# One modulated block and two further layers over 256 tokens

A Trainium2 kernel in Tile, and a series of changes to it. Each change is traced through the code, then its result is given.

`Net` pushes 256 tokens of width 1024 through one modulated block and two further layers, each a mixing stage, an output projection and a feed-forward stage. `self.plan` lists every weight piece; `weight` takes them strictly in that order, and each piece is loaded into a `raw` or `raw0` tile and, unless it is planned with `split` False as the `ada_w` pieces are, split by ACT and DVE into a rounded `whi` and a remainder `wlo`. Matmuls add the three products hi·hi, hi·lo and lo·hi in PSUM, with `acc` holding two banks per token tile. `wout` and `ff` finish token tile 0 first and defer the last blocks of tile 1 behind `issue_after(last)`, so their weights stay live meanwhile. Data order comes from tracked tile accesses, and the number of slots per tag bounds how many pieces can be live.

## The inputs

The reference program's inputs, by name, type and shape:

~~~text
x: float32 [1, 256, 1024]
c: float32 [1, 1024]
ada_w: float32 [1, 1024, 6144]
ada_b: float32 [1, 6144]
norm_mix_w: float32 [1, 1024]
norm_mlp_w: float32 [1, 1024]
w_in: float32 [1, 1024, 3624]
hg_lb_logits: float32 [1, 512]
hg_onorm_w: float32 [1, 512]
cv_w: float32 [1, 31, 256]
cv_b: float32 [1, 256]
cv_ln_w: float32 [1, 256]
cv_ln_b: float32 [1, 256]
w_out: float32 [1, 1024, 1024]
mlp_w1: float32 [1, 1024, 4096]
mlp_w2: float32 [1, 4096, 1024]
final_norm_w: float32 [1024]
p_2: float32 [2, 1, 256, 256]
a_w_in_2: float32 [1, 1024, 2080]
a_q_norm_2: float32 [1, 256]
a_w_uq_2: float32 [1, 256, 768]
a_kv_norm_2: float32 [1, 256]
a_w_ukv_2: float32 [1, 256, 1024]
a_w_out_2: float32 [1, 1024, 1024]
c_w_in_2: float32 [1, 1024, 3088]
c_b_f_2: float32 [1, 16]
c_w_out_2: float32 [1, 1024, 1024]
ffn_w1_2: float32 [2, 1024, 2816]
ffn_w3_2: float32 [2, 1024, 2816]
ffn_w2_2: float32 [2, 2816, 1024]
ln1_g_2: float32 [2, 1024]
ln1_b_2: float32 [2, 1024]
ln2_g_2: float32 [2, 1024]
ln2_b_2: float32 [2, 1024]
ple_w_proj_2: float32 [2, 256, 1024]
ple_w_gate_2: float32 [2, 1024, 1024]
ple_b_gate_2: float32 [2, 1024]
~~~

## The kernel

This version passes the check below. Parts that the changes do not touch are left out, as marked.

~~~python
import math
from contextlib import ExitStack, contextmanager, nullcontext
from itertools import zip_longest
import numpy as np
import concourse.bass as bass
import concourse.tile as tile
from concourse import mybir
from concourse.masks import make_identity
F32 = mybir.dt.float32
F32R = mybir.dt.float32r
U8 = mybir.dt.uint8
AF = mybir.ActivationFunctionType
ALU = mybir.AluOpType
AX = mybir.AxisListType
PSUM = bass.MemoryType.PSUM
P = 128
T = 256
D = 1024
KT = 8
NEG = -1e30
TINY = 1e-30
ALPHA = 4.0 ** 0.25
N_MASK = 7
# ... lines 24 to 36 left out
class Net:
    def __init__(self, ctx, tc, a, out):
        self.ctx, self.tc, self.nc, self.a, self.out = ctx, tc, tc.nc, a, out
        self.const = ctx.enter_context(tc.tile_pool(name="const", bufs=1))
        self.wp = ctx.enter_context(tc.tile_pool(name="wp", bufs=1))
        self.xp = ctx.enter_context(tc.tile_pool(name="xp", bufs=1))
        self.sm = ctx.enter_context(tc.tile_pool(name="sm", bufs=4))
# ... lines 44 to 51 left out
    def nm(self, s):
        self.uid += 1
        return f"{s}_{self.uid}"
    def ps(self, ring="ps"):
        ring = self.rings.get(ring, ring)
        return self.pp.tile([P, 512], F32, tag=ring, name=self.nm(ring), bufs=self.ring_bufs)
    def psum(self, bufs, rings={}):
        self.rings = rings
        return self.tc.tile_pool(name=self.nm("psum"), bufs=bufs, space=PSUM, reuse_waits="tile")
    def side_ps(self):
        return self.ps(self.side_ring)
    def small(self, shape, tag, bufs=4, dt=F32):
        return self.sm.tile(shape, dt, tag=tag, name=self.nm(tag), bufs=bufs)
    SPLITS, RAWS, PARTS, RAWS0, EXTRA = 5, 7, 7, 8, 3
    def mat(self, name, lead):
        m = self.a[name][lead]
        return m[0] if len(m.shape) == 3 else m
    def piece(self, name, lead, r0, r1, c0, c1, split=True):
        self.plan.append((name, lead, r0, r1, c0, c1, split))
    def _load(self, i):
        name, lead, r0, r1, c0, c1, _ = self.plan[i]
        nk, n = (r1 - r0) // P, c1 - c0
        if i < self.start_pieces and name == "ada_w":
            r = self.phase.tile([P, 1024], F32, tag="raw0", name=self.nm("raw0"), bufs=self.RAWS0)[:, :nk * n]
        else:
            r = self.wp.tile([P, 1024], F32, tag="raw", name=self.nm("raw"), bufs=self.RAWS)[:, :nk * n]
# ... lines 78 to 80 left out
    def _split(self, i):
# ... lines 82 to 98 left out
        hi = pool.tile([P, 1024], F32R, tag="whi" + sfx, name=self.nm("whi"), bufs=bufs)[:, :nk * n]
        lo = pool.tile([P, 1024], F32R, tag="wlo" + sfx, name=self.nm("wlo"), bufs=bufs)[:, :nk * n]
        self.split(hi, lo, r)
        self.ready[i] = cols(hi), cols(lo)
    def weight(self, *key):
        i = self.used
        assert self.plan[i][:6] == key, (self.plan[i], key)
        self.used += 1
        self.prefetch(i + 1 + self.ahead)
        return self.ready.pop(i)
    def prefetch(self, n):
        while True:
# ... lines 111 to 116 left out
            else:
                break
    def up_keys(self, name, lead, c0, n=256):
        if n <= P:
            return [(name, lead, 0, D, c0, c0 + n)]
        return [(name, lead, r, r + 512, c0, c0 + n) for r in (0, 512)]
    def down_keys(self, name, lead, r0, n=256, c=D):
        return [(name, lead, r, r + P, 0, c) for r in range(r0, r0 + n, P)]
    def plan_all(self, keys, split=True):
        for k in keys:
            self.piece(*k, split)
    def fetch(self, keys):
        parts = [self.weight(*k) for k in keys]
        return sum((p[0] for p in parts), []), sum((p[1] for p in parts), [])
    def up_w(self, *a, **k):
        return self.fetch(self.up_keys(*a, **k))
    def down_w(self, *a, **k):
        return self.fetch(self.down_keys(*a, **k))
    def split(self, hi, lo, src):
        self.nc.scalar.copy(hi, src)
        self.nc.vector.tensor_tensor(lo, src, hi.bitcast(F32), op=ALU.subtract)
    @staticmethod
    def blocks(x, ks=range(KT)):
        return [x[0][:, k, :] for k in ks], [x[1][:, k, :] for k in ks]
    def ws(self, out, w, cols, x):
        wh, wl = w
        xh, xl = x
        mm = self.nc.tensor.matmul
        n = len(wh)
        for k in range(n):
            mm(out, wh[k][:, cols], xh[k], start=k == 0, stop=False)
            mm(out, wh[k][:, cols], xl[k], start=False, stop=False)
        for k in range(n):
            mm(out, wl[k][:, cols], xh[k], start=False, stop=k == n - 1)
    def as_(self, outs, x, ti, w, colss, st=True, sp=True):
        wh, wl = w
        xh, xl = x
        t = self.tsl(ti)
        mm = self.nc.tensor.matmul
        n = len(wh)
        for k in range(n):
            for s, xx in enumerate((xh, xl)):
                for o, c in zip(outs, colss):
                    mm(o, xx[k][:, t], wh[k][:, c], start=st and k == 0 and s == 0, stop=False)
        for k in range(n):
            for o, c in zip(outs, colss):
                last = mm(o, xh[k][:, t], wl[k][:, c], start=False, stop=sp and k == n - 1)
        return last.ins
    def rstd(self, out, var, eps, scale=1.0):
        nc = self.nc
        t = self.small([P, 1], "rs_t")
        nc.vector.tensor_scalar(t, var, scale, eps, op0=ALU.mult, op1=ALU.add)
        return nc.gpsimd.tensor_tensor(out, t, self.half, op=ALU.pow).ins
    def transpose_half(self, src, h, ring):
        p = self.ps(ring)
        for j in range(4):
            k = 4 * h + j
            self.nc.tensor.transpose(p[:, j * P:(j + 1) * P], src[:, k * P:(k + 1) * P], self.ident)
        return p.rearrange("p (k t) -> p k t", k=4)
    def tsl(self, ti):
        return slice(ti * P, (ti + 1) * P)
    def new_x(self):
        xh = self.xp.tile([P, KT, T], F32R, tag="xh", name=self.nm("xh"), bufs=2)
        xl = self.xp.tile([P, KT, T], F32R, tag="xl", name=self.nm("xl"), bufs=2)
        return xh, xl
    def square_sum(self, y):
        ss = self.small([P, 1], "n_ss")
        junk = self.big("xn", [P, D], bufs=2)
        self.nc.scalar.activation(out=junk, in_=y, func=AF.Square, accum_out=ss)
        return ss
    HALVES = (slice(0, 512), slice(512, D))
    def to_feature(self, src, ti, x, h, ring="ac"):
        ts, ks = self.tsl(ti), slice(4 * h, 4 * h + 4)
        p = self.transpose_half(src, h, ring)
        self.split(x[0][:, ks, ts], x[1][:, ks, ts], p)
    def ln_tile(self, ti, x, g, b):
        nc = self.nc
        y = self.xtok[ti]
        st = self.small([P, 2, 6], "n_st")
        for h in range(2):
            s = self.HALVES[h]
            nc.vector.scalar_tensor_tensor(y[:, s], y[:, s], ALPHA, self.acc[ti][h], op0=ALU.mult, op1=ALU.add)
            nc.vector.bn_stats(st[:, h, :], y[:, s])
        mv = self.small([P, 2], "n_mv")
        nc.vector.bn_aggr(mv, st.rearrange("p a b -> p (a b)"))
        rs = self.small([P, 1], "n_rs")
        self.rstd(rs, mv[:, 1:2], 1e-5)
        for s in self.HALVES:
            nc.vector.scalar_tensor_tensor(y[:, s], y[:, s], mv[:, 0:1], g[:, s], op0=ALU.subtract, op1=ALU.mult)
        for h in range(2):
            s = self.HALVES[h]
            nc.vector.scalar_tensor_tensor(y[:, s], y[:, s], rs, b[:, s], op0=ALU.mult, op1=ALU.add)
            self.to_feature(y, ti, x, h)
# ... lines 210 to 244 left out
    def final_norm_tile(self, ti, x, g):
        rs = self.gated_residual(ti, 1)
        y = self.xtok[ti]
        for h in range(2):
            s = self.HALVES[h]
            self.nc.vector.scalar_tensor_tensor(y[:, s], y[:, s], rs, g[:, s], op0=ALU.mult, op1=ALU.mult)
            self.to_feature(y, ti, x, h)
    def load_vectors(self):
        nc, a = self.nc, self.a
        c = self.const
        self.ident = c.tile([P, P], F32, name="ident")
        make_identity(nc, self.ident)
        self.half = c.tile([P, 1], F32, name="half")
        nc.vector.memset(self.half, -0.5)
        self.ones = c.tile([P, P], F32, name="ones")
        nc.vector.memset(self.ones, 1.0)
        self.eps6 = c.tile([P, 1], F32, name="eps6")
        nc.vector.memset(self.eps6, 1e-6)
        self.sel = c.tile([P, P], F32, name="sel")
        nc.gpsimd.memset(self.sel, 0.0)
        for g in range(4):
            nc.gpsimd.memset(self.sel[32 * g:32 * g + 1, :], 1.0)
        self.zero = self.big("zero", [P, 512], F32R)
        nc.vector.memset(self.zero.bitcast(F32), 0.0)
        with self.tc.issue_after(self.group([("c", 8)], "vecs0", nc.sync)()):
            p = self.ps()
            for i in range(self.WARM):
                nc.tensor.matmul(p, self.zero[:, :P], self.zero, start=i == 0, stop=i == self.WARM - 1)
    def group(self, items, name, queue):
        nc = self.nc
        rows = self.phase.tile([P, P], F32, tag="vrows", name=self.nm("vrows"), bufs=2)
        r = 0
        pos = {}
        for key, n in items:
            ap = self.a[key]
            ap = ap.rearrange("a b -> (a b)") if len(ap.shape) == 2 else ap
            queue.dma_start(out=rows[r:r + n, :], in_=ap.rearrange("(r f) -> r f", f=P))
            pos[key] = r
            r += n
        def finish():
            p = self.ps()
            last = nc.tensor.transpose(p[:, :r], rows[:r, :], self.ident[:r, :r])
            t = self.const.tile([P, r], F32, name=name)
            nc.vector.tensor_copy(t, p[:, :r])
            for key, n in items:
                self.v[key] = t[:, pos[key]:pos[key] + n]
            return last.ins
        return finish
    def more_vectors(self):
        nc, a, c = self.nc, self.a, self.const
        vectors = self.group([("norm_mlp_w", 8), ("hg_onorm_w", 4), ("hg_lb_logits", 4), ("cv_b", 2), ("cv_ln_w", 2),
                              ("cv_ln_b", 2), ("a_q_norm_2", 2), ("a_kv_norm_2", 2)], "vecs2", nc.gpsimd)
        cw = self.phase.tile([P, 256], F32, name="cvrows")
        nc.gpsimd.memset(cw, 0.0)
        for j in range(4):
            n = 8 if j < 3 else 7
            nc.gpsimd.dma_start(out=cw[32 * j:32 * j + n, :], in_=a["cv_w"][0][j::4, :])
        self.rope = c.tile([P, 2, 2, 16], F32, name="rope")
        nc.gpsimd.dma_start(out=self.rope.rearrange("p a b c -> p (a b c)"), in_=a["rope"])
        m32 = self.phase.tile([P, N_MASK * 64], mybir.dt.int32, name="m32")
        nc.gpsimd.dma_start(out=m32, in_=a["masks"])
        self.bf = c.tile([16, 1], F32, name="bf")
        nc.gpsimd.dma_start(out=self.bf, in_=a["c_b_f_2"].rearrange("o f -> f o"))
        yield
        vectors()
        p = self.ps()
        for j in range(4):
            r = slice(32 * j, 32 * j + 32)
            for b in range(8):
                nc.tensor.matmul(p[r, 8 * b:8 * b + 8], cw[32 * j:32 * j + 8, 32 * b:32 * b + 32],
                                 self.ident[32 * j:32 * j + 8, 32 * j:32 * j + 8], start=True, stop=True)
        w4 = self.phase.tile([P, 64, 1], F32, name="cvw4")
        nc.vector.tensor_copy(w4.rearrange("p a b -> p (a b)"), p[:, :64])
        eye = self.phase.tile([P, 1, 32], F32, name="eye")
        for g in range(4):
            r = slice(32 * g, 32 * g + 32)
            nc.vector.tensor_copy(eye[r, 0, :], self.ident[r, r])
        self.cvs = self.xp.tile([P, 64, 32], F32, tag="rows", name="cvs", bufs=1)
        nc.gpsimd.tensor_tensor(self.cvs, eye.to_broadcast([P, 64, 32]), w4.to_broadcast([P, 64, 32]), op=ALU.mult)
        self.mask = c.tile([P, N_MASK, 64], U8, name="masks")
        with self.tc.issue_after(self.last_f):
            nc.vector.tensor_copy(self.mask.rearrange("p a b -> p (a b)"), m32)
        self.mlamask = c.tile([P, 3 * P], F32, name="mlamask")
        nc.gpsimd.memset(self.mlamask, 0.0)
        self.carry = c.tile([P, 3 * P], F32, name="carry")
        nc.gpsimd.memset(self.carry, 1.0)
        for ti in range(2):
            n = P * (ti + 1)
            e = self.COLS[ti].stop
            nc.gpsimd.memset(self.mlamask[0:64, e - 64:e], NEG)
            t = self.carry[:, self.COLS[ti]]
            nc.gpsimd.affine_select(out=t, in_=t, pattern=[[-1, n]], compare_op=ALU.is_gt, fill=0.0,
                                    base=ti * P - 1, channel_multiplier=1)
        self.rep = c.tile([32, P], F32, name="rep")
        for g in range(4):
            nc.vector.tensor_copy(self.rep[:, 32 * g:32 * g + 32], self.ident[:32, :32])
        self.lower_bound()
        yield
# ... lines 343 to 355 left out
    def together(*gens):
        for _ in zip_longest(*gens):
            pass
    def drain(self, left=0):
        while len(self.active) + len(self.sides) > left:
            self.advance()
            if not left:
                self.prefetch(min(self.splitted + 1, self.used + self.PARTS))
    def weave(self, main, steps, depth=2):
        self.depth = depth
        for _ in main:
            self.advance(steps)
    def up_units(self, w, x, p):
        for i in range(2):
            self.ws(p[:, i, :], w, slice(i * P, (i + 1) * P), x)
            if i == 0:
                yield
    def tok_units(self, w, x, p, n=256):
        for ti in range(2):
            self.as_([p[:, ti, :]], x, ti, w, [slice(0, n)])
            if ti == 0:
                yield
    def bank(self, n=256, ring="ps"):
        return self.ps(ring)[:, :2 * n].rearrange("p (c t) -> p c t", c=2)
    def big(self, tag, shape, dt=F32, bufs=1):
        return self.phase.tile(shape, dt, tag=tag, name=self.nm(tag), bufs=bufs)
    def ada(self):
# ... lines 383 to 387 left out
        self.cb = c.tile([P, 8, 32], F32, name="cb")
        nc.vector.tensor_copy(self.cb, ca.unsqueeze(2).to_broadcast([P, 8, 32]))
        self.modc = c.tile([P, 4, 8], F32, name="modc")
    def plan_ada(self, m, q):
        self.plan_all(self.up_keys("ada_w", 0, m * D + q * 256), False)
    def ada_piece(self, m, q):
        nc = self.nc
        w = sum((self.weight(*k) for k in self.up_keys("ada_w", 0, m * D + q * 256)), [])
        p = self.ps()
        for k in range(8):
            g = k % 4
            nc.tensor.matmul(p[32 * g:32 * g + 32, :256], self.cb[:, k, :], w[k], start=k < 4, stop=k >= 4)
        s = self.small([P, 256], "ada_s", bufs=2)
        self.ada_copy = nc.scalar.copy(s, p[:, :256]).ins
        yield
        if m in (2, 5):
            o = self.grow[:, m // 3, q * 256:(q + 1) * 256]
            nc.tensor.matmul(p[:, 256:512], self.sel, s, start=True, stop=True)
            nc.vector.tensor_tensor(o, p[:, 256:512], o, op=ALU.add)
        else:
            for i in range(2):
                nc.tensor.matmul(p[:, 256 + i:257 + i], s[:, i * P:(i + 1) * P], self.sel[:, 0:1], start=True, stop=True)
            o = self.modc[:, {0: 0, 1: 1, 3: 2, 4: 3}[m], 2 * q:2 * q + 2]
            b = 8 * m + 2 * q
            nc.vector.tensor_tensor(o, p[:, 256:258], self.v["ada_b"][:, b:b + 2], op=ALU.add)
            if m in (1, 4):
                nw = self.v["norm_mix_w"] if m == 1 else self.v["norm_mlp_w"]
                nc.vector.scalar_tensor_tensor(o, o, 1.0, nw[:, 2 * q:2 * q + 2], op0=ALU.add, op1=ALU.mult)
    def gate_bias(self, m):
        self.nc.scalar.dma_start(out=self.grow[:, m // 3, :],
                                 in_=self.a["ada_b"][0][m * D:(m + 1) * D].partition_broadcast(P))
    def load_tokens(self):
        self.xtok = []
        for ti in range(2):
            t = self.xp.tile([P, D], F32, tag="xtok", name=self.nm("xtok"), bufs=2)
            self.nc.scalar.dma_start(out=t, in_=self.a["x"][0][self.tsl(ti), :])
            self.xtok.append(t)
    def first_norm(self):
        nc = self.nc
        self.xt1 = self.big("xt", [P, KT, T])
        for ti in range(2):
# ... lines 429 to 433 left out
            for h in range(2):
                nc.scalar.copy(self.xt1[:, 4 * h:4 * h + 4, self.tsl(ti)], self.transpose_half(xn, h, "ac"))
    def modulate(self, x, q):
        nc = self.nc
        xh, xl = x
        for k in (2 * q, 2 * q + 1):
            f = self.big("xf", [P, T], bufs=3)
            self.last_f = nc.vector.tensor_scalar(f, self.xt1[:, k, :], self.modc[:, 1, k:k + 1],
                                                  self.modc[:, 0, k:k + 1], op0=ALU.mult, op1=ALU.add).ins
            self.split(xh[:, k, :], xl[:, k, :], f)
    WARM = 12
    FIRST = [(2816, 296), (512, 512), (0, 512)]
    def plan_start(self):
        for m in (1, 0):
            self.plan_ada(m, 0)
        for q in range(4):
            for i, (c0, n) in enumerate(self.FIRST):
                if i < 2 and q < 3:
                    self.plan_ada(1 - i, q + 1)
                self.piece("w_in", 0, 256 * q, 256 * q + 256, c0, c0 + n)
        self.start_pieces = len(self.plan)
    def start(self):
        nc = self.nc
        z = self.zero
        banks = [[self.pp.tile([P, 512], F32, tag=f"first{i}_{j}", name=f"first{i}_{j}", bufs=1)
                  for j in range(2)] for i in range(3)]
        x = self.new_x()
        self.ahead = 0
        self.together(self.ada_piece(1, 0), self.ada_piece(0, 0))
        self.ahead, first = self.SPLITS, self.ada_copy
        for q in range(4):
            self.modulate(x, q)
            if q == 1:
                more = self.more_vectors()
            if q >= 1 and q < 3:
                with self.tc.issue_after(self.norm_pow):
                    next(more)
            ada = []
            for f, ((c0, n), bk) in enumerate(zip(self.FIRST, banks)):
                self.together(*ada)
                if f < 2 and q < 3:
                    ada = [self.ada_piece(1 - f, q + 1)]
                    with self.tc.issue_after(first) if q == 0 else nullcontext():
                        next(ada[0])
                else:
                    ada = []
                with self.tc.issue_after(first) if q == 0 else nullcontext():
                    wh, wl = self.weight("w_in", 0, 256 * q, 256 * q + 256, c0, c0 + n)
                for u in range(0, n, P):
                    b, half = bk[u // 256], u % 256 // P
                    m = min(P, n - u)
                    o = b[:m, half * T:half * T + T]
                    if q == 0 and half == 0:
                        nc.tensor.matmul(b[:m], z[:, :m], z, start=True, stop=False)
                    last = q == 3 and (half == 1 or m < P)
                    for i in range(2):
                        k = 2 * q + i
                        w = wh[i][:, u:u + m]
                        nc.tensor.matmul(o, w, x[0][:, k, :], start=False, stop=False)
                        nc.tensor.matmul(o, w, x[1][:, k, :], start=False, stop=False)
                        nc.tensor.matmul(o, wl[i][:, u:u + m], x[0][:, k, :], start=False, stop=last and i == 1)
        return x, banks
    HP = 32 + T
# ... lines 497 to 499 left out
    ADAS = [(m, q) for m in (3, 4, 2, 5) for q in range(4)]
    def plan_mix1(self):
        ada = list(self.ADAS)
        for (kind, g, c0), n in zip(self.MIX1, self.ADA1):
            self.plan_all(self.up_keys("w_in", 0, c0))
            for _ in range(n):
                self.plan_ada(*ada.pop(0))
        assert not ada
    def lower_bound(self):
# ... lines 509 to 517 left out
        self.lb = self.const.tile([P, 4], F32, name="lb")
        nc.vector.tensor_tensor(self.lb, lbe, lbe, op=ALU.subtract)
        self.lb1 = self.const.tile([P, 4], F32, name="lb1m")
# ... lines 521 to 598 left out
    def wait_for(self, *keys):
        while not all(k in self.got for k in keys):
            yield
    def convolve(self):
# ... lines 603 to 621 left out
        self.grow = self.xp.tile([P, 2, D], F32, tag="rows", name="grow", bufs=1)
# ... lines 623 to 649 left out
    def hgrn(self, g):
# ... lines 651 to 654 left out
        nc.gpsimd.memset(at, 0.0)
        def level(lv, kt, qt):
            p = self.side_ps()
            for h in range(2):
# ... lines 659 to 704 left out
        nc.scalar.copy(al, p[:, 256:].rearrange("p (h i) -> p h i", h=2))
        yield from self.wait_for(("hi", g), ("hg", g))
        o = q[:, hs, :]
        pv = self.bank(256, self.side_ring)
# ... lines 709 to 729 left out
    def dsa(self):
# ... lines 731 to 734 left out
        for ti in range(2):
# ... lines 736 to 757 left out
            nc.vector.tensor_scalar(sc, sc, -2e38, NEG, op0=ALU.is_gt, op1=ALU.mult)
            nc.gpsimd.affine_select(out=sc, in_=sc, pattern=[[-1, n]], compare_op=ALU.is_ge, fill=NEG,
                                    base=ti * P, channel_multiplier=1)
        yield from self.wait_for(("sv", 0))
        def logits(lg, p, j):
            nc.vector.scalar_tensor_tensor(lg, p, 0.125, mask, op0=ALU.mult, op1=ALU.add)
        for hp in range(2):
            yield from self.pair(lambda j: (sq[64 * j:64 * j + 64, hp, :], sk[64 * j:64 * j + 64, hp, :]), logits,
                                 lambda j, s: sv[:, s, 64 * (2 * hp + j):64 * (2 * hp + j) + 64], mh, ml, 4 + hp)
    COLS = (slice(0, P), slice(P, 3 * P))
    def scores(self, qk):
        p = self.side_ps()
        q, k = qk
        for ti in range(2):
            self.nc.tensor.matmul(p[:, self.COLS[ti]], q[:, self.tsl(ti)], k[:, :P * (ti + 1)], start=True, stop=True)
        return p[:, :3 * P]
    def softmax(self, lg):
        nc = self.nc
        pr = self.big("sm_p", [P, 3 * P], bufs=self.pbufs)
        mx = self.small([P, 2], "sm_m")
        su = self.small([P, 2], "sm_s")
        for ti in range(2):
            c = self.COLS[ti]
            nc.vector.tensor_reduce(mx[:, ti:ti + 1], lg[:, c], axis=AX.X, op=ALU.max, negate=True)
            nc.scalar.activation(out=pr[:, c], in_=lg[:, c], func=AF.Exp, bias=mx[:, ti:ti + 1],
                                 accum_out=su[:, ti:ti + 1])
        rc = self.small([P, 2], "sm_r")
        nc.vector.reciprocal(rc, su)
        for ti in range(2):
            c = self.COLS[ti]
            nc.vector.tensor_scalar(pr[:, c], pr[:, c], rc[:, ti:ti + 1], None, op0=ALU.mult)
        return pr
    def transposed(self, pr):
# ... lines 791 to 796 left out
        return st
    def values(self, sts, v, mh, ml, kt):
        nc = self.nc
        po = self.side_ps()
        o = [po[64 * j:64 * j + 64] for j in range(2)]
        for j in range(2):
            nc.tensor.matmul(o[j][:, 0:P], v(j, 0), sts[j][:, 0:P], start=True, stop=True)
        for j in range(2):
            nc.tensor.matmul(o[j][:, P:T], v(j, 0), sts[j][:, P:2 * P], start=True, stop=False)
        for j in range(2):
            nc.tensor.matmul(o[j][:, P:T], v(j, 1), sts[j][:, 2 * P:3 * P], start=False, stop=True)
        self.split(mh[:, kt, :], ml[:, kt, :], po[:, :T])
    def pair(self, qk, logits, v, mh, ml, kt, probs=None):
        ps = [self.scores(qk(j)) for j in range(2)]
        prs = []
        for j in range(2):
            if probs is None:
                lg = self.big("lg", [P, 3 * P], bufs=2)
                logits(lg, ps[j], j)
                prs.append(self.softmax(lg))
            else:
                prs.append(probs(ps[j]))
        yield
        sts = [self.transposed(pr) for pr in prs]
        yield
        self.values(sts, v, mh, ml, kt)
    def down(self, ti, xs, w, first, last):
        return self.as_(self.acc[ti], xs, ti, w, self.HALVES, st=first, sp=last)
    def new_acc(self):
        self.acc = [[self.ps("ac"), self.ps("ac")] for _ in range(2)]
    LATE = 2, 2
    def finish(self, ti):
        with self.tc.high_priority(offset=400):
            self.finish_tile(ti)
    def wout(self, name, ms, order, extra=None):
        self.new_acc()
        n = len(order)
        late = []
        for i, k in enumerate(order):
            if i == 2 and extra:
                self.extra = extra()
            w = self.down_w(name, 0, k * 256)
            xs = self.blocks(ms, (2 * k, 2 * k + 1))
            last = self.down(0, xs, w, i == 0, i == n - 1)
            if i >= n - self.LATE[0]:
                late.append((xs, w))
            else:
                self.down(1, xs, w, i == 0, False)
        self.finish(0)
        with self.tc.issue_after(last):
            for i, (xs, w) in enumerate(late):
                self.down(1, xs, w, len(late) == n and i == 0, i == len(late) - 1)
        self.finish(1)
    def plan_wout(self, name, order):
        for k in order:
            self.plan_all(self.down_keys(name, 0, k * 256))
    def brows(self, *aps):
        t = self.xp.tile([P, 2, D], F32, tag="rows", name=self.nm("rows"), bufs=1)
        for k, ap in enumerate(aps):
            self.nc.scalar.dma_start(out=t[:, k, :], in_=ap.partition_broadcast(P))
        return [t[:, k, :] for k in range(len(aps))]
    def ff(self, n, up, name, lead):
        pend = []
        for c in range(n + 1):
            if c < n:
                cur = up(c)
            if c > 0:
                if c == 1:
                    self.new_acc()
                w = self.down_w(name, lead, (c - 1) * 256)
                last = self.down(0, prev, w, c == 1, c == n)
                if c > n - self.LATE[1]:
                    pend.append((prev, w))
                else:
                    self.down(1, prev, w, c == 1, False)
            prev = cur
        self.finish(0)
        with self.tc.issue_after(last):
            for i, (h, w) in enumerate(pend):
                self.down(1, h, w, False, i == len(pend) - 1)
        self.finish(1)
    def ff_split(self, t):
        h = self.big("ff_h", [P, 2, T], F32R, bufs=4)
        l = self.big("ff_l", [P, 2, T], F32R, bufs=4)
        self.split(h, l, t)
        return self.blocks((h, l), range(2))
    def up_pair(self, w, x):
        p = self.bank()
        for _ in self.up_units(w, x, p):
            pass
        return p
    def token_first(self, ws, x):
        ps = [self.bank() for _ in ws]
        for ti in range(2):
            for p, w in zip(ps, ws):
                self.as_([p[:, ti, :]], x, ti, w, [slice(0, 256)])
            yield ti, [p[:, ti, :] for p in ps]
# ... lines 894 to 902 left out
    def mlp(self, x):
# ... lines 904 to 911 left out
        first = self.ff_token_first(ts)
        def up(c):
            if c < 2:
                return first[c]
            p = self.up_pair(self.up_w("mlp_w1", 0, c * 256), x)
            r = self.big("ff_r", [P, 2, T], bufs=2)
            nc.scalar.activation(out=r, in_=p, func=AF.Relu)
            nc.vector.tensor_mul(r, r, p)
            return self.ff_split(r)
        self.ff(16, up, "mlp_w2", 0)
    def plan_mlp(self):
        for c in range(2):
            self.plan_all(self.up_keys("mlp_w1", 0, c * 256))
        for c in range(17):
            if 2 <= c < 16:
                self.plan_all(self.up_keys("mlp_w1", 0, c * 256))
            if c > 0:
                self.plan_all(self.down_keys("mlp_w2", 0, (c - 1) * 256))
    def swiglu(self, x, i):
        nc = self.nc
        x = self.blocks(x)
        ws = [self.up_w(n, i, 0) for n in ("ffn_w1_2", "ffn_w3_2")]
        t = self.big("ff_r", [P, 2, T], bufs=2)
        for ti, (p1, p3) in self.token_first(ws, x):
            nc.scalar.activation(out=t[:, ti, :], in_=p1, func=AF.Silu)
            nc.vector.tensor_mul(t[:, ti, :], t[:, ti, :], p3)
        first = self.ff_token_first([t])
        def up(c):
            if c == 0:
                return first[0]
            p1 = self.up_pair(self.up_w("ffn_w1_2", i, c * 256), x)
            r = self.big("ff_r", [P, 2, T], bufs=2)
            nc.scalar.activation(out=r, in_=p1, func=AF.Silu)
            p3 = self.up_pair(self.up_w("ffn_w3_2", i, c * 256), x)
            nc.vector.tensor_mul(r, r, p3)
            return self.ff_split(r)
        self.ff(11, up, "ffn_w2_2", i)
    def plan_swiglu(self, i):
        for c in range(12):
            if c < 11:
                for n in ("ffn_w1_2", "ffn_w3_2"):
                    self.plan_all(self.up_keys(n, i, c * 256))
            if c > 0:
                self.plan_all(self.down_keys("ffn_w2_2", i, (c - 1) * 256))
    MIX2 = [("sbv", 0, 1568), ("cq", 0, 0), ("kv", 0, 256), ("kr", 0, 512), ("sbq", 0, 544), ("sbk", 0, 1056),
            ("uq", 0, 0), ("sbq", 1, 800), ("ukv", 0, 0), ("sbk", 1, 1312), ("sbv", 1, 1824)]
    def plan_mix2(self):
        for kind, g, c0 in self.MIX2:
            if kind == "uq":
                self.plan_all(self.down_keys("a_w_uq_2", 0, 0, c=768))
            elif kind == "ukv":
                self.plan_all(self.down_keys("a_w_ukv_2", 0, 0))
            else:
                self.plan_all(self.up_keys("a_w_in_2", 0, c0, 32 if kind == "kr" else 256))
# ... lines 966 to 972 left out
    def latent(self, cn, gain, tag):
# ... lines 974 to 984 left out
        return self.blocks((ch, cl), range(2))
    def rotate(self, dst, src, hn):
        nc = self.nc
        sh = [P, hn, 16]
# ... lines 989 to 1000 left out
    def mix2(self, x):
# ... lines 1002 to 1004 left out
        W = "a_w_in_2"
# ... lines 1006 to 1018 left out
        for kind, g, c0 in self.MIX2[2:]:
# ... lines 1020 to 1078 left out
            yield
    def mla_pair(self, hp, qt, ktk, va, mh, ml):
        nc, big = self.nc, self.big
        sc = 96.0 ** -0.5
# ... lines 1083 to 1091 left out
        yield
        def logits(lg, p, j):
            nc.vector.scalar_tensor_tensor(lg, p, sc, self.mlamask, op0=ALU.mult, op1=ALU.add)
        yield from self.pair(lambda j: (hT[j][:, 0, :], hT[j][:, 1, :]), logits, lambda j, s: va[:, s, 2 * hp + j, :],
                             mh, ml, hp)
    def sb_pair(self, hp, sq, sk, sv, mh, ml):
        nc, big = self.nc, self.big
        def probs(z):
# ... lines 1100 to 1115 left out
    def plan_mix3(self):
        W = "c_w_in_2"
        for g in range(2):
            self.plan_all(self.up_keys(W, 0, 2048 + 256 * g))
        self.plan_all(self.up_keys(W, 0, 3072, 16))
        for g in range(4):
            for b in (0, 1024) + ((2048,) if g > 1 else ()):
                self.plan_all(self.up_keys(W, 0, b + 256 * g))
    def mix3(self, x):
        nc, big = self.nc, self.big
        W = "c_w_in_2"
# ... lines 1127 to 1139 left out
        nc.scalar.activation(out=e, in_=u, func=AF.Abs)
        nc.scalar.activation(out=e, in_=e, func=AF.Exp, scale=-1.0)
        nc.scalar.activation(out=e, in_=e, func=AF.Ln, bias=1.0)
        nc.vector.scalar_tensor_tensor(u, u, 0.0, e, op0=ALU.min, op1=ALU.subtract)
        dc = big("fx_d", [16, T])
        nc.vector.memset(e, 1.0)
        nc.vector.tensor_tensor_scan(dc, e, u, 0.0, op0=ALU.mult, op1=ALU.add)
        dtok = big("fx_dt", [P, 2, 16])
        nd = big("fx_nd", [P, 16, T])
        def decays():
            p = self.ps("ac")
            for ti in range(2):
                nc.tensor.transpose(p[:, 16 * ti:16 * ti + 16], dc[:, self.tsl(ti)], self.ident[:16, :16])
            nc.vector.tensor_copy(dtok, p[:, :32].rearrange("p (a b) -> p a b", a=2))
            nc.vector.tensor_scalar(dc, dc, -1.0, None, op0=ALU.mult)
            nc.gpsimd.dma_start(out=nd[0:1, :, :], in_=dc)
            nc.gpsimd.partition_broadcast(nd.rearrange("p h t -> p (h t)"), nd[0:1].rearrange("p h t -> p (h t)"))
        for g in range(4):
            q = big("fxq", [P, 2, T], bufs=2)
            k = big("fxk", [P, 2, T], bufs=2)
            if g > 1:
                vs.append(big("fxv", [P, 2, 256], bufs=3))
            for i, t in enumerate((q, k) + ((vs[g],) if g > 1 else ())):
                w = self.up_w(W, 0, 1024 * i + 256 * g)
                p = self.bank()
                yield from (self.tok_units if i == 2 else self.up_units)(w, x, p)
                if i == 0:
                    nc.scalar.activation(out=t, in_=p, func=AF.Copy, scale=0.125)
                else:
                    nc.scalar.copy(t, p)
                if g == 0 and i == 0:
                    decays()
                yield
            for hp in range(2):
                self.sides.append(self.fox_pair(2 * g + hp, hp, q, k, vs[g], nd, dtok, mh, ml))
            if g >= 1:
                self.drain(2)
    def fox_pair(self, kt, hp, q, k, v, nd, dtok, mh, ml):
        nc, big = self.nc, self.big
        def logits(lg, p, j):
            h = 2 * kt + j
            db = big("fx_db", [P, 3 * P], bufs=2)
            for ti in range(2):
                c = self.COLS[ti]
                nc.gpsimd.tensor_scalar(db[:, c], nd[:, h, :P * (ti + 1)], dtok[:, ti, h:h + 1], None, op0=ALU.add)
            for c in (0, 2 * P):
                nc.gpsimd.affine_select(out=db[:, c:c + P], in_=db[:, c:c + P], pattern=[[-1, P]],
                                        compare_op=ALU.is_ge, fill=NEG, base=0, channel_multiplier=1)
            nc.vector.tensor_tensor(lg, p, db, op=ALU.add)
        yield from self.pair(lambda j: (q[64 * j:64 * j + 64, hp, :], k[64 * j:64 * j + 64, hp, :]), logits,
                             lambda j, s: v[:, s, 64 * (2 * hp + j):64 * (2 * hp + j) + 64], mh, ml, kt)
    def ple_proj(self, xs, w):
        out = []
        for ti in range(2):
            o = self.big("ple_o", [P, D], bufs=2)
            for s in self.HALVES:
                p = self.ps()
                self.as_([p], xs, ti, w, [s])
                self.nc.scalar.copy(o[:, s], p)
            out.append(o)
        return out
    def plan_ple(self, i):
        for c in range(4):
            self.plan_all(self.up_keys("ple_w_gate_2", i, c * 256))
    def ple(self, x, i, pp, row):
        nc, big = self.nc, self.big
        last = i == 1
        x = self.blocks(x)
        if not last:
            nx = self.new_x()
        for h in range(2):
            ws = [self.up_w("ple_w_gate_2", i, 512 * h + 256 * c) for c in range(2)]
            for ti in range(2):
                s = self.HALVES[h]
                y = self.xtok[ti]
                p = self.ps()
                for c in range(2):
                    self.as_([p[:, 256 * c:256 * (c + 1)]], x, ti, ws[c], [slice(0, 256)])
                t = big("ff_r", [P, 512], bufs=2)
                nc.vector.tensor_add(t, p, row[:, s])
                nc.scalar.activation(out=t, in_=t, func=AF.Sigmoid)
                nc.vector.tensor_mul(t, t, pp[ti][:, s])
                nc.vector.tensor_add(y[:, s], y[:, s], t)
                if last:
                    nc.sync.dma_start(out=self.out[0][self.tsl(ti), s], in_=y[:, s])
                else:
                    self.to_feature(y, ti, nx, h)
        return None if last else nx
    @contextmanager
    def more_parts(self, name):
        self.extra_until, self.ahead = self.ends[name], self.SPLITS + self.EXTRA
        yield
        self.extra_until, self.ahead = 0, self.SPLITS
    def new_phase(self, name):
        return self.tc.tile_pool(name=name, bufs=1, reuse_waits="tile")
    def sigmoid_tables(self):
        self.tc.keep_in_program_order(self.nc.scalar.preload_act_table_set("sigmoid_and_others"))
    def exp_log_tables(self):
        self.tc.keep_in_program_order(self.nc.scalar.preload_act_table_set("natural_log_exp_and_others"))
def plan(n):
    n.plan_start()
    n.plan_mix1()
    n.plan_wout("w_out", [3, 2, 0, 1])
    n.plan_mlp()
    n.ends["mlp"] = len(n.plan)
    for i in range(2):
        if i == 0:
            n.plan_mix2()
        else:
            n.plan_mix3()
        name, order = WOUT2[i]
        n.plan_wout(name, order[:2])
        n.piece("p_2", i, 0, T, 0, 256)
        n.plan_all(n.down_keys("ple_w_proj_2", i, 0))
        n.plan_wout(name, order[2:])
        n.plan_swiglu(i)
        n.plan_ple(i)
        n.ends[f"ff{i}"] = len(n.plan)
WOUT2 = [("a_w_out_2", [2, 0, 1, 3]), ("c_w_out_2", [0, 1, 2, 3])]
def run_block1(n):
    with n.psum(1, {"ac": "ps"}) as n.pp:
        n.ring_bufs = 2
        with n.new_phase("start") as n.phase:
            n.sigmoid_tables()
            n.load_vectors()
# ... lines 1265 to 1289 left out
        def finish(ti):
            if not y:
                y.append(n.new_x())
            n.final_norm_tile(ti, y[0], fg)
# ... lines 1294 to 1296 left out
def run_layer(n, i, x):
    a = n.a
    rows = n.brows(a["ln1_g_2"][i], a["ln1_b_2"][i])
    with n.new_phase(f"mix{i + 2}") as n.phase:
# ... lines 1301 to 1304 left out
        n.drain()
        ms = n.ms
    with n.new_phase(f"ff{i}") as n.phase, n.more_parts(f"ff{i}"):
        prow = n.big("prow", [P, D])
        n.nc.scalar.dma_start(out=prow, in_=a["ple_b_gate_2"][i].partition_broadcast(P))
        x = n.new_x()
        n.finish_tile = lambda ti: n.ln_tile(ti, x, *rows)
        name, order = WOUT2[i]
        n.wout(name, ms, order, extra=lambda: (n.weight("p_2", i, 0, T, 0, 256), n.down_w("ple_w_proj_2", i, 0)))
        pp = n.ple_proj(*n.extra)
        y = []
        rows2 = n.brows(a["ln2_g_2"][i], a["ln2_b_2"][i])
        def finish(ti):
            if not y:
                y.append(n.new_x())
            n.ln_tile(ti, y[0], *rows2)
        n.finish_tile = finish
        n.swiglu(x, i)
        return n.ple(y[0], i, pp, prow)
def body(tc, a, out):
    with ExitStack() as ctx:
        n = Net(ctx, tc, a, out)
        plan(n)
        x = run_block1(n)
        x = run_layer(n, 0, x)
        run_layer(n, 1, x)
_INS = ['x', 'c', 'ada_w', 'ada_b', 'norm_mix_w', 'norm_mlp_w', 'w_in', 'hg_lb_logits', 'hg_onorm_w', 'cv_w', 'cv_b',
        'cv_ln_w', 'cv_ln_b', 'w_out', 'mlp_w1', 'mlp_w2', 'final_norm_w', 'p_2', 'a_w_in_2', 'a_q_norm_2', 'a_w_uq_2',
        'a_kv_norm_2', 'a_w_ukv_2', 'a_w_out_2', 'c_w_in_2', 'c_b_f_2', 'c_w_out_2', 'ffn_w1_2', 'ffn_w3_2',
        'ffn_w2_2', 'ln1_g_2', 'ln1_b_2', 'ln2_g_2', 'ln2_b_2', 'ple_w_proj_2', 'ple_w_gate_2', 'ple_b_gate_2']
_OUTS = [((1, 256, 1024), 'float32')]
def kernel(**inputs):
# ... lines 1337 to 1347 left out
    for name, arr in named.items():
        arrays[f"in_{name}_dram"] = arr
        args[name] = nc.dram_tensor(f"in_{name}_dram", arr.shape, _mybir.dt.from_np(arr.dtype), kind="ExternalInput").ap()
    outs = []
    for i, (shape, dtype) in enumerate(_OUTS):
        dt = _mybir.dt.from_np(_np.dtype(dtype))
        outs.append(nc.dram_tensor(f"out_{i}_dram", shape, dt, kind="ExternalOutput").ap())
# ... lines 1355 to 1360 left out
~~~

## The check

Each version is built for the chip and then run in the instruction-level simulator with its race detector on. The run must end, and the outputs must be finite and agree with the reference within bounds. A version can fail by a data race (a PSUM bank conflict among them), a semaphore race, a deadlock, NaN or inf, wrong values, a read of memory that it has not written, or a refusal by the build. The simulator fills memory that was never written with NaN and refuses most reads of bytes that still belong to an earlier tile. Tile gives a tile its slot at its first write; tiles of one tag take their slots in the order in which the code first writes them, while other ready work may be reordered; a deadlock over slots is found when the kernel is built.

## Change 1, to the kernel above

~~~diff
--- before.py
+++ after.py
@@ -264,12 +264,7 @@
         nc.gpsimd.memset(self.sel, 0.0)
         for g in range(4):
             nc.gpsimd.memset(self.sel[32 * g:32 * g + 1, :], 1.0)
-        self.zero = self.big("zero", [P, 512], F32R)
-        nc.vector.memset(self.zero.bitcast(F32), 0.0)
-        with self.tc.issue_after(self.group([("c", 8)], "vecs0", nc.sync)()):
-            p = self.ps()
-            for i in range(self.WARM):
-                nc.tensor.matmul(p, self.zero[:, :P], self.zero, start=i == 0, stop=i == self.WARM - 1)
+        self.group([("c", 8)], "vecs0", nc.sync)()
     def group(self, items, name, queue):
         nc = self.nc
         rows = self.phase.tile([P, P], F32, tag="vrows", name=self.nm("vrows"), bufs=2)
@@ -283,12 +278,11 @@
             r += n
         def finish():
             p = self.ps()
-            last = nc.tensor.transpose(p[:, :r], rows[:r, :], self.ident[:r, :r])
+            nc.tensor.transpose(p[:, :r], rows[:r, :], self.ident[:r, :r])
             t = self.const.tile([P, r], F32, name=name)
             nc.vector.tensor_copy(t, p[:, :r])
             for key, n in items:
                 self.v[key] = t[:, pos[key]:pos[key] + n]
-            return last.ins
         return finish
     def more_vectors(self):
         nc, a, c = self.nc, self.a, self.const
@@ -441,7 +435,7 @@
             self.last_f = nc.vector.tensor_scalar(f, self.xt1[:, k, :], self.modc[:, 1, k:k + 1],
                                                   self.modc[:, 0, k:k + 1], op0=ALU.mult, op1=ALU.add).ins
             self.split(xh[:, k, :], xl[:, k, :], f)
-    WARM = 12
+    WARM = 1
     FIRST = [(2816, 296), (512, 512), (0, 512)]
     def plan_start(self):
         for m in (1, 0):
@@ -454,7 +448,8 @@
         self.start_pieces = len(self.plan)
     def start(self):
         nc = self.nc
-        z = self.zero
+        z = self.big("zero", [P, 512], F32R)
+        nc.vector.memset(z.bitcast(F32), 0.0)
         banks = [[self.pp.tile([P, 512], F32, tag=f"first{i}_{j}", name=f"first{i}_{j}", bufs=1)
                   for j in range(2)] for i in range(3)]
         x = self.new_x()
@@ -484,7 +479,8 @@
                     m = min(P, n - u)
                     o = b[:m, half * T:half * T + T]
                     if q == 0 and half == 0:
-                        nc.tensor.matmul(b[:m], z[:, :m], z, start=True, stop=False)
+                        for r in range(self.WARM):
+                            nc.tensor.matmul(b[:m], z[:, :m], z, start=r == 0, stop=False)
                     last = q == 3 and (half == 1 or m < P)
                     for i in range(2):
                         k = 2 * q + i
@@ -855,9 +851,11 @@
         for k, ap in enumerate(aps):
             self.nc.scalar.dma_start(out=t[:, k, :], in_=ap.partition_broadcast(P))
         return [t[:, k, :] for k in range(len(aps))]
-    def ff(self, n, up, name, lead):
+    def ff(self, n, up, name, lead, extra=None):
         pend = []
         for c in range(n + 1):
+            if c == self.PLE_AT and extra:
+                extra()
             if c < n:
                 cur = up(c)
             if c > 0:
@@ -871,6 +869,8 @@
                     self.down(1, prev, w, c == 1, False)
             prev = cur
         self.finish(0)
+        if extra and self.PLE_AT > n:
+            extra()
         with self.tc.issue_after(last):
             for i, (h, w) in enumerate(pend):
                 self.down(1, h, w, False, i == len(pend) - 1)
@@ -927,6 +927,7 @@
                 self.plan_all(self.up_keys("mlp_w1", 0, c * 256))
             if c > 0:
                 self.plan_all(self.down_keys("mlp_w2", 0, (c - 1) * 256))
+    PLE_AT = 12
     def swiglu(self, x, i):
         nc = self.nc
         x = self.blocks(x)
@@ -945,13 +946,16 @@
             p3 = self.up_pair(self.up_w("ffn_w3_2", i, c * 256), x)
             nc.vector.tensor_mul(r, r, p3)
             return self.ff_split(r)
-        self.ff(11, up, "ffn_w2_2", i)
+        self.ff(11, up, "ffn_w2_2", i, lambda: self.ple_proj(i))
     def plan_swiglu(self, i):
-        for c in range(12):
+        for c in range(13):
+            if c == self.PLE_AT:
+                self.piece("p_2", i, 0, T, 0, 256)
+                self.plan_all(self.down_keys("ple_w_proj_2", i, 0))
             if c < 11:
                 for n in ("ffn_w1_2", "ffn_w3_2"):
                     self.plan_all(self.up_keys(n, i, c * 256))
-            if c > 0:
+            if 0 < c < 12:
                 self.plan_all(self.down_keys("ffn_w2_2", i, (c - 1) * 256))
     MIX2 = [("sbv", 0, 1568), ("cq", 0, 0), ("kv", 0, 256), ("kr", 0, 512), ("sbq", 0, 544), ("sbk", 0, 1056),
             ("uq", 0, 0), ("sbq", 1, 800), ("ukv", 0, 0), ("sbk", 1, 1312), ("sbv", 1, 1824)]
@@ -1188,8 +1192,9 @@
             nc.vector.tensor_tensor(lg, p, db, op=ALU.add)
         yield from self.pair(lambda j: (q[64 * j:64 * j + 64, hp, :], k[64 * j:64 * j + 64, hp, :]), logits,
                              lambda j, s: v[:, s, 64 * (2 * hp + j):64 * (2 * hp + j) + 64], mh, ml, kt)
-    def ple_proj(self, xs, w):
-        out = []
+    def ple_proj(self, i):
+        xs, w = self.weight("p_2", i, 0, T, 0, 256), self.down_w("ple_w_proj_2", i, 0)
+        self.plep = out = []
         for ti in range(2):
             o = self.big("ple_o", [P, D], bufs=2)
             for s in self.HALVES:
@@ -1197,7 +1202,6 @@
                 self.as_([p], xs, ti, w, [s])
                 self.nc.scalar.copy(o[:, s], p)
             out.append(o)
-        return out
     def plan_ple(self, i):
         for c in range(4):
             self.plan_all(self.up_keys("ple_w_gate_2", i, c * 256))
@@ -1248,10 +1252,7 @@
         else:
             n.plan_mix3()
         name, order = WOUT2[i]
-        n.plan_wout(name, order[:2])
-        n.piece("p_2", i, 0, T, 0, 256)
-        n.plan_all(n.down_keys("ple_w_proj_2", i, 0))
-        n.plan_wout(name, order[2:])
+        n.plan_wout(name, order)
         n.plan_swiglu(i)
         n.plan_ple(i)
         n.ends[f"ff{i}"] = len(n.plan)
@@ -1310,8 +1311,7 @@
         x = n.new_x()
         n.finish_tile = lambda ti: n.ln_tile(ti, x, *rows)
         name, order = WOUT2[i]
-        n.wout(name, ms, order, extra=lambda: (n.weight("p_2", i, 0, T, 0, 256), n.down_w("ple_w_proj_2", i, 0)))
-        pp = n.ple_proj(*n.extra)
+        n.wout(name, ms, order)
         y = []
         rows2 = n.brows(a["ln2_g_2"][i], a["ln2_b_2"][i])
         def finish(ti):
@@ -1320,7 +1320,7 @@
             n.ln_tile(ti, y[0], *rows2)
         n.finish_tile = finish
         n.swiglu(x, i)
-        return n.ple(y[0], i, pp, prow)
+        return n.ple(y[0], i, n.plep, prow)
 def body(tc, a, out):
     with ExitStack() as ctx:
         n = Net(ctx, tc, a, out)
~~~

The change shifts the `zero` memset into `start`, drops the warm-up matmuls of `load_vectors`, and runs `ple_proj` inside `ff` after `finish(0)` instead of after `wout`. Two things are to be checked: whether `plan_swiglu` lists `p_2` and `ple_w_proj_2` where `ple_proj` asks for them, and whether the `whi` and `wlo` slots cover the weights in `pend` plus those three pieces.

`plan_swiglu` now runs `for c in range(13):`. Down pieces are listed under `if 0 < c < 12:`, so pass 11 lists block 10, the last of 11. Pass 12 lists `p_2` and the two `ple_w_proj_2` pieces alone. In the `ff` call of `swiglu`, `n` is 11 and `range(n + 1)` ends at 11, so `c == self.PLE_AT` never holds, while `self.PLE_AT > n` is 12 > 11. `ple_proj` therefore runs once, after every down fetch, and takes `p_2` and then `down_w`, the order of the plan. `plan_ple` follows, as `n.ple` does.

`pend` collects the passes with `c > n - self.LATE[1]`, that is 10 and 11: two blocks of two pieces, four `whi` and four `wlo`. With the three new pieces that makes seven, and `PARTS` is 7. Whatever the slot count, which `_split` sets in lines left out, the deferred matmuls need none of the three. They queue behind `last`, set by `last = self.down(0, prev, w, c == 1, c == n)` in pass 11, whose pieces all precede `p_2` in the plan. `pend` can drain without `ple_proj`, so no circle forms.

Verdict: it passes the check.

Result: the version passed the check.

## Change 2, to the kernel above

~~~diff
--- before.py
+++ after.py
@@ -133,7 +133,7 @@
     def down_w(self, *a, **k):
         return self.fetch(self.down_keys(*a, **k))
     def split(self, hi, lo, src):
-        self.nc.scalar.copy(hi, src)
+        self.last_hi = self.nc.scalar.copy(hi, src).ins
         self.nc.vector.tensor_tensor(lo, src, hi.bitcast(F32), op=ALU.subtract)
     @staticmethod
     def blocks(x, ks=range(KT)):
@@ -460,9 +460,10 @@
         x = self.new_x()
         self.ahead = 0
         self.together(self.ada_piece(1, 0), self.ada_piece(0, 0))
-        self.ahead, first = self.SPLITS, self.ada_copy
+        self.ahead = self.SPLITS
         for q in range(4):
             self.modulate(x, q)
+            first = self.last_hi
             if q == 1:
                 more = self.more_vectors()
             if q >= 1 and q < 3:
~~~

The change records the last `hi` copy of `split` in `last_hi` and makes it, in place of `ada_copy`, the instruction behind which the first pass of `start` queues the ACT work of its `issue_after(first)` blocks. Two things are to be checked: whether that copy depends on nothing traced inside the `issue_after(first)` blocks, and whether `last_hi` names a copy of `modulate` when `first` is taken.

For `q` = 0, `modulate` handles `k` = 0 and 1, so `first` is the ACT copy into `xh[:, 1, :]`. It reads `f`, which DVE computes from `xt1` and `modc[:, 0:2, 1]`. Those values are written by `ada_piece(1, 0)` and `ada_piece(0, 0)`, and `self.together(self.ada_piece(1, 0), self.ada_piece(0, 0))` exhausts both generators before the loop. Both `issue_after(first)` blocks open after `modulate` has returned. Slots of one tag follow code order, so the copy waits for no tile first written inside them, and the new edges all point back to earlier work.

`split` also serves the weight pieces through `self.split(hi, lo, r)`, which rebinds `last_hi`. `modulate` fetches no weight; its loop body ends in `self.split(xh[:, k, :], xl[:, k, :], f)`, and `first = self.last_hi` is the next line of `start`. The local name keeps that copy while splits inside the blocks rebind the attribute. Values taken at `q` > 0 go unused, because both blocks test `if q == 0`.

Verdict: it passes the check.

Result: the version passed the check.

## Change 3, on top of change 2

~~~diff
--- before.py
+++ after.py
@@ -398,7 +398,7 @@
             g = k % 4
             nc.tensor.matmul(p[32 * g:32 * g + 32, :256], self.cb[:, k, :], w[k], start=k < 4, stop=k >= 4)
         s = self.small([P, 256], "ada_s", bufs=2)
-        self.ada_copy = nc.scalar.copy(s, p[:, :256]).ins
+        nc.scalar.copy(s, p[:, :256])
         yield
         if m in (2, 5):
             o = self.grow[:, m // 3, q * 256:(q + 1) * 256]
@@ -766,11 +766,13 @@
             yield from self.pair(lambda j: (sq[64 * j:64 * j + 64, hp, :], sk[64 * j:64 * j + 64, hp, :]), logits,
                                  lambda j, s: sv[:, s, 64 * (2 * hp + j):64 * (2 * hp + j) + 64], mh, ml, 4 + hp)
     COLS = (slice(0, P), slice(P, 3 * P))
-    def scores(self, qk):
+    def scores(self, q, k, bias=None):
         p = self.side_ps()
-        q, k = qk
+        mm = self.nc.tensor.matmul
+        if bias:
+            mm(p[:, :3 * P], *bias, start=True, stop=False)
         for ti in range(2):
-            self.nc.tensor.matmul(p[:, self.COLS[ti]], q[:, self.tsl(ti)], k[:, :P * (ti + 1)], start=True, stop=True)
+            mm(p[:, self.COLS[ti]], q[:, self.tsl(ti)], k[:, :P * (ti + 1)], start=not bias, stop=ti == 1 or not bias)
         return p[:, :3 * P]
     def softmax(self, lg):
         nc = self.nc
@@ -808,7 +810,7 @@
             nc.tensor.matmul(o[j][:, P:T], v(j, 1), sts[j][:, 2 * P:3 * P], start=False, stop=True)
         self.split(mh[:, kt, :], ml[:, kt, :], po[:, :T])
     def pair(self, qk, logits, v, mh, ml, kt, probs=None):
-        ps = [self.scores(qk(j)) for j in range(2)]
+        ps = [self.scores(*qk(j)) for j in range(2)]
         prs = []
         for j in range(2):
             if probs is None:
@@ -1146,15 +1148,25 @@
         nc.vector.memset(e, 1.0)
         nc.vector.tensor_tensor_scan(dc, e, u, 0.0, op0=ALU.mult, op1=ALU.add)
         dtok = big("fx_dt", [P, 2, 16])
-        nd = big("fx_nd", [P, 16, T])
+        nd = big("fx_nd", [64, 3 * P], F32R)
+        nc.vector.memset(nd.bitcast(F32), 0.0)
+        pick = big("fx_pick", [64, 16], F32R)
+        for r in (0, 32):
+            nc.vector.tensor_copy(pick[r:r + 32, :], self.ident[r:r + 32, r:r + 16])
+        causal = big("fx_causal", [P, 3 * P])
+        nc.gpsimd.memset(causal, 0.0)
+        for c in (0, 2 * P):
+            nc.gpsimd.affine_select(out=causal[:, c:c + P], in_=causal[:, c:c + P], pattern=[[-1, P]],
+                                    compare_op=ALU.is_ge, fill=NEG, base=0, channel_multiplier=1)
         def decays():
             p = self.ps("ac")
             for ti in range(2):
                 nc.tensor.transpose(p[:, 16 * ti:16 * ti + 16], dc[:, self.tsl(ti)], self.ident[:16, :16])
             nc.vector.tensor_copy(dtok, p[:, :32].rearrange("p (a b) -> p a b", a=2))
-            nc.vector.tensor_scalar(dc, dc, -1.0, None, op0=ALU.mult)
-            nc.gpsimd.dma_start(out=nd[0:1, :, :], in_=dc)
-            nc.gpsimd.partition_broadcast(nd.rearrange("p h t -> p (h t)"), nd[0:1].rearrange("p h t -> p (h t)"))
+            hi = nd[0:16, P:3 * P]
+            nc.scalar.activation(out=hi, in_=dc, func=AF.Copy, scale=-1.0)
+            nc.vector.scalar_tensor_tensor(nd[32:48, P:3 * P], dc, -1.0, hi.bitcast(F32), op0=ALU.mult, op1=ALU.subtract)
+            nc.vector.tensor_copy(nd[:, 0:P], nd[:, P:2 * P])
         for g in range(4):
             q = big("fxq", [P, 2, T], bufs=2)
             k = big("fxk", [P, 2, T], bufs=2)
@@ -1172,23 +1184,19 @@
                     decays()
                 yield
             for hp in range(2):
-                self.sides.append(self.fox_pair(2 * g + hp, hp, q, k, vs[g], nd, dtok, mh, ml))
+                self.sides.append(self.fox_pair(2 * g + hp, hp, q, k, vs[g], nd, pick, causal, dtok, mh, ml))
             if g >= 1:
                 self.drain(2)
-    def fox_pair(self, kt, hp, q, k, v, nd, dtok, mh, ml):
-        nc, big = self.nc, self.big
+    def fox_pair(self, kt, hp, q, k, v, nd, pick, causal, dtok, mh, ml):
         def logits(lg, p, j):
-            h = 2 * kt + j
-            db = big("fx_db", [P, 3 * P], bufs=2)
             for ti in range(2):
                 c = self.COLS[ti]
-                nc.gpsimd.tensor_scalar(db[:, c], nd[:, h, :P * (ti + 1)], dtok[:, ti, h:h + 1], None, op0=ALU.add)
-            for c in (0, 2 * P):
-                nc.gpsimd.affine_select(out=db[:, c:c + P], in_=db[:, c:c + P], pattern=[[-1, P]],
-                                        compare_op=ALU.is_ge, fill=NEG, base=0, channel_multiplier=1)
-            nc.vector.tensor_tensor(lg, p, db, op=ALU.add)
-        yield from self.pair(lambda j: (q[64 * j:64 * j + 64, hp, :], k[64 * j:64 * j + 64, hp, :]), logits,
-                             lambda j, s: v[:, s, 64 * (2 * hp + j):64 * (2 * hp + j) + 64], mh, ml, kt)
+                self.nc.vector.scalar_tensor_tensor(lg[:, c], p[:, c], dtok[:, ti, 2 * kt + j:2 * kt + j + 1], causal[:, c],
+                                                    op0=ALU.add, op1=ALU.add)
+        def qk(j):
+            r, h = slice(64 * j, 64 * j + 64), 2 * kt + j
+            return q[r, hp, :], k[r, hp, :], (pick[:, h:h + 1].to_broadcast([64, P]), nd)
+        yield from self.pair(qk, logits, lambda j, s: v[:, s, 64 * (2 * hp + j):64 * (2 * hp + j) + 64], mh, ml, kt)
     def ple_proj(self, xs, w):
         out = []
         for ti in range(2):
~~~

The change replaces the broadcast decay tile of `fox_pair` by a bias matmul of `pick` and `nd` into the score bank, and adds a `causal` tile. Two things are to be checked: whether `pick` and `nd` give the negated decay of head `h` in every column of `COLS`, and whether the flags in `scores` make both score matmuls add onto that bias.

The `pick` loop copies `self.ident[r:r + 32, r:r + 16]` for `r` = 0 and 32, so rows h and 32 + h hold a 1 in column h. `decays` puts the rounded negative of `dc` in rows 0:16 of `nd`, the remainder in rows 32:48, columns 128 to 383, then copies columns 128:256 to 0:128. Each output row thus gets the negated decay of keys 0–127 in `COLS[0]` and 0–255 in `COLS[1]`. The bias matmul has `start=True` over 384 columns, and both score matmuls have `start=not bias`, False, so the flags do add.

The row tiles decide. `pick` and `nd` lie on partitions 0:64. For `j` = 1, `r` is 64:128, so `q` and `k` lie on partitions 64:128, another row tile of the array. Both matmuls write the same `p` across all 128 partitions and share columns 0:128. The Trainium skill's page "PSUM — Partial Sum Buffer" states that different row tiles must not access one bank at the same time and that software must synchronise them. No wait separates the two `mm` calls, so they race, on the chip as well.

Verdict: it fails with a data race.

Result: the version failed with a data race.

~~~text
PsumBankConflict: PSUM bank conflict (core 0): PE WRITE(ac_1419_8359) and the earlier PE WRITE(ac_1419_8359) both use PSUM bank 2, partitions 0-31, and nothing orders them: the earlier instruction is PE instruction #5102 and engine PE is only synchronized with PE instructions through #5074. PSUM collision: two Tensor Engine matmuls from different row tiles (stationary operands at SBUF partitions 0 and 64, tiling mode 64x128) write the same PSUM bank quadrant (partitions 0-127 and 0-127) without ordering. The PE array runs different row tiles of one tiling mode concurrently; on trn2 this is NRT error 1004 (PSUM_COLLISION) at 4 or more fp32 columns per matmul and silently wrong sums at 1-2 columns. Order the two with a semaphore wait, or put them on different banks. (neuron-cc's scheduler fences such pairs, in a pass concourse does not run; Tile serializes the accesses to each PSUM bank.)
[cut]
~~~
